# A change to a kernel

A Trainium2 kernel in Tile. Each change is traced through the code before it is run; then its result is given, and at the end why.

## The inputs

From the reference program:

~~~python
D_MODEL = 1024
BATCH = 1
SEQ = 1024
DEPTH = 2
EPS = 1e-6
ROPE_THETA = 10000.0
MASK_VALUE = -1e30
DN_HEADS = 4
DN_DK = 128
DN_DV = 128
DN_CONV = 4
DN_CHUNK = 64
SC_CHANNELS = 512
SC_CONV = 3
HG_HEADS = 4
HG_DK = 128
HG_DV = 128
HG_CHUNK = 64
SWA_PATTERNS = ((128, 1), (512, 4), (2048, 16))
SWA_HEADS = 4
SWA_DH = 128
FFN_HIDDEN = -(-8 * D_MODEL // (3 * 256)) * 256
DN_W = DN_HEADS * DN_DK
DN_VW = DN_HEADS * DN_DV
AB_SPLITS = (2 * DN_W + DN_VW, DN_VW, DN_HEADS, DN_HEADS, SC_CHANNELS, SC_CHANNELS, SC_CHANNELS)
AB_IN = sum(AB_SPLITS)
AB_OUT = DN_VW + SC_CHANNELS
HG_W = HG_HEADS * HG_DK
HG_VW = HG_HEADS * HG_DV
SWA_W = len(SWA_PATTERNS) * SWA_HEADS * SWA_DH
CD_SPLITS = (HG_W, HG_W, HG_VW, HG_VW, SWA_W, SWA_W, SWA_W)
CD_IN = sum(CD_SPLITS)
CD_OUT = HG_VW + SWA_HEADS * SWA_DH
N_EVEN = (DEPTH + 1) // 2
N_ODD = DEPTH // 2
kernel_name = 'hybrid_deltanet_shortconv_hgrn2_dilated_swa'
_drawn_inputs = setup_inputs
def setup_inputs(seed: int = 0) -> dict:
    key = jax.random.key(seed)
    keys = iter(jax.random.split(key, 24))
    f32 = jnp.float32
    def dense(shape, fan_in):
        return jax.random.normal(next(keys), shape, f32) * (fan_in ** -0.5)
    def gain(shape):
        return 1.0 + 0.02 * jax.random.normal(next(keys), shape, f32)
    x = jax.random.normal(next(keys), (BATCH, SEQ, D_MODEL), f32)
    norm_mix_g = gain((DEPTH, D_MODEL))
    norm_ffn_g = gain((DEPTH, D_MODEL))
    norm_final_g = gain((D_MODEL,))
    ab_w_in = dense((N_EVEN, D_MODEL, AB_IN), D_MODEL)
    dn_conv_w = dense((N_EVEN, DN_CONV, 2 * DN_W + DN_VW), DN_CONV)
    dn_a_log = jnp.log(jax.random.uniform(next(keys), (N_EVEN, DN_HEADS), f32, 1.0, 16.0))
    dt = jnp.exp(jax.random.uniform(next(keys), (N_EVEN, DN_HEADS), f32, math.log(1e-3), math.log(1e-1)))
    dn_dt_bias = dt + jnp.log(-jnp.expm1(-dt))
    dn_norm_g = gain((N_EVEN, DN_DV))
    sc_conv_w = dense((N_EVEN, SC_CONV, SC_CHANNELS), SC_CONV)
    ab_w_out = dense((N_EVEN, AB_OUT, D_MODEL), AB_OUT)
    cd_w_in = dense((N_ODD, D_MODEL, CD_IN), D_MODEL)
    hg_lower_bounds = 0.1 * jax.random.normal(next(keys), (N_ODD, HG_W), f32)
    hg_norm_g = gain((N_ODD, HG_DV))
    cd_w_out = dense((N_ODD, CD_OUT, D_MODEL), CD_OUT)
    ffn_w_gate = dense((DEPTH, D_MODEL, FFN_HIDDEN), D_MODEL)
    ffn_w_up = dense((DEPTH, D_MODEL, FFN_HIDDEN), D_MODEL)
    ffn_w_down = dense((DEPTH, FFN_HIDDEN, D_MODEL), FFN_HIDDEN)
    return {'x': x, 'norm_mix_g': norm_mix_g, 'norm_ffn_g': norm_ffn_g, 'norm_final_g': norm_final_g,
            'ab_w_in': ab_w_in, 'dn_conv_w': dn_conv_w, 'dn_a_log': dn_a_log, 'dn_dt_bias': dn_dt_bias,
            'dn_norm_g': dn_norm_g, 'sc_conv_w': sc_conv_w, 'ab_w_out': ab_w_out,
            'cd_w_in': cd_w_in, 'hg_lower_bounds': hg_lower_bounds, 'hg_norm_g': hg_norm_g,
            'cd_w_out': cd_w_out, 'ffn_w_gate': ffn_w_gate, 'ffn_w_up': ffn_w_up, 'ffn_w_down': ffn_w_down}
def setup_inputs(seed=0):
    import zlib
    import numpy as np
    out = dict(_drawn_inputs(seed))
    spreads = {}
    factors = {'norm_ffn_g': 3.262, 'norm_final_g': 2.998, 'dn_norm_g': 7.178, 'hg_norm_g': 8.0}
    for name, (base, spread) in spreads.items():
        noise = np.random.default_rng([zlib.crc32(name.encode()), seed]).standard_normal(out[name].shape)
        drawn = base * np.exp(spread * noise) if base else spread * noise
        out[name] = jnp.asarray(drawn.astype(out[name].dtype))
    for name, factor in factors.items():
        out[name] = (out[name] * factor).astype(out[name].dtype)
    return out
~~~

## The kernel

This version passes the check below. Parts that the changes do not touch are left out, as marked.

~~~python
from contextlib import ExitStack
import numpy as np
import concourse.bass as bass
import concourse.tile as tile
from concourse import mybir
from concourse._compat import with_exitstack
F32 = mybir.dt.float32
F32R = mybir.dt.float32r
I32 = mybir.dt.int32
AF = mybir.ActivationFunctionType
ALU = mybir.AluOpType
PSUM = bass.MemoryType.PSUM
# ... lines 13 to 19 left out
HT = 512
# ... lines 21 to 41 left out
def hybrid_trunk_kernel(ctx: ExitStack, tc: tile.TileContext, x_t, w_all, w_down, w_ba, vecs, c_f, c_i, c_rope, out):
    nc = tc.nc
    V, S, G, T = nc.vector, nc.scalar, nc.gpsimd, nc.tensor
# ... lines 45 to 53 left out
    ring = ctx.enter_context(pool("ring", side="right"))
# ... lines 55 to 80 left out
        return ring.tile([P, 2, DM], F32R, tag="w", name="w", bufs=4)
# ... lines 82 to 85 left out
            raw = ring.tile([P, DM], F32, tag="raw", name="raw", bufs=2)
# ... lines 87 to 108 left out
    def proj(w, hn, order=range(KT), o=None, first=True, last=True, late=False):
# ... lines 110 to 114 left out
        return tuple(p.tile([P, KH, HT], F32R, tag="hn", name=name + "hl"[z], bufs=n) for z in range(2))
# ... lines 116 to 150 left out
        def sums(self, half, cols=ALL, ahead=0):
# ... lines 152 to 217 left out
    class Up:
        def __init__(self, layer, left):
# ... lines 220 to 225 left out
            self.x, self.y, self.z, self.u2, self.g1, self.c22 = {}, {}, {}, {}, {}, {}
# ... lines 227 to 230 left out
        def raw(self, kind, f, spare=False):
            t = self.left.tile([P, DM], F32, tag="spare", name="raw", bufs=1) if spare else \
                ring.tile([P, DM], F32, tag="raw", name="raw", bufs=2)
            dma(t, self.source(kind, f))
            return t
# ... lines 236 to 298 left out
        def p6(self, f, t2):
            self.prod(self.x[f], f, "s2", t2, first=False)
            s = self.u2[f] = self.kept(f < 3, "u2")
# ... lines 302 to 317 left out
        def end12(self, f, b22):
# ... lines 319 to 322 left out
            V.tensor_tensor(h, self.u2.pop(f), z, op=ADD)
# ... lines 324 to 430 left out
                return self.left.tile([P, DM], F32, tag="spare", name="raw", bufs=1)
# ... lines 432 to 434 left out
                return ring.tile([P, DM], F32, tag="raw", name="raw", bufs=2)
# ... lines 436 to 441 left out
                q = (p or hnp).tile([P, KH, HT], F32R, tag="hn", name="hidq", bufs=6 if p else 8)
# ... lines 443 to 478 left out
            weight(0)
            ask_w(spare())
            self.p5(f, t1, psg())
            operand(hx)
            operand(hx)
            self.p7(f, t3)
            self.add22(f)
            weight(1)
            self.combine(f - 1)
            self.ask(f)
            weight(2)
            x = self.bank = psu()
            for k in range(NF // 2):
                w, b = self.lead_w[k // 8], self.lead[k // 2]
                c = slice(k % 8 * P, k % 8 * P + P)
                mm3(x, [(w[:, 0, c], w[:, 1, c], b[:, k % 2, :], b[:, 2 + k % 2, :])], k == 0, k == NF // 2 - 1,
                    skip_group_check=True)
            self.end(f, t4, b22)
        def turn(self, tr, row, b11, b21, hx, close, left, right):
            def sub(eng, dst, x, y):
                eng.tensor_tensor(dst, x, y, op=SUB)
            xa = hx.tile([P, 2, DM], F32, tag="hn", name="xa", bufs=6)
            xu = hx.tile([P, 2, DM], F32R, tag="hn", name="xu", bufs=6)
            for i, kind in enumerate("gu"):
                dma(xa[:, i, :], self.source(kind, 1))
            ga, sa = xa[:, 0, :], xa[:, 1, :]
            w2 = self.raw("g", 2, True)
            u0, g0 = (ring.tile([P, DM], F32, tag="raw", name="raw", bufs=2) for _ in range(2))
            dma(g0, self.source("g", 0))
            dma(u0, self.source("u", 0))
            V.tensor_tensor(sa[:, HT:], sa[:, :HT], sa[:, HT:], op=ADD)
            sub(V, sa[:, :HT], sa[:, HT:], ga[:, :HT])
            split(xu[:, 0, :], xu[:, 1, :], sa)
            self.named(1, xu, "s2", "s1")
            self.part_a(0, g0)
            self.part_a(1, ga)
            self.part_a(2, w2)
            s = self.sums(g0, u0)
            sub(G, u0[:, :HT], g0[:, :HT], u0[:, :HT])
            sub(G, g0[:, HT:], g0[:, HT:], s[:, :HT])
            low = self.prepared(0, s, "s2", "s1")
            self.p1(0, b11)
            low()
            parts = tr.sums(1)
            y = self.y[0] = psg()
            self.prod(y, 0, "a12", b21, last=False, ks=(0,))
            dg = tr.inverse(*parts)
            self.prod(y, 0, "a12", b21, first=False, ks=(1, 2, 3))
            pb = tr.spread(dg)
            self.p1(1, b11)
            self.p2(1, b21, psg())
            self.p1(2, b11)
            self.p2(2, b21, psm())
            tr.short.close()
            self.snaps = left("snaps")
            (a0, b0), (a1, b1) = tr.h[0], tr.h[1]
            lo, hi = slice(0, 2), slice(2, 4)
            t1, b22 = quarter(name="t1"), quarter(name="b22")
            t2, t3, t4 = quarter(hx, "t2"), quarter(hx, "t3"), quarter(hx, "t4")
            self.t12 = t1, t2
            def comb(t, dst, x, y, between=lambda: None):
                for c in (lo, hi):
                    sub(V, dst[:, c, :], x[:, c, :], y[:, c, :])
                    high(t, dst, (c,))
                    if c is lo:
                        between()
            def high(t, src, cs=(lo, hi)):
                for c in cs:
                    S.copy(t[0][:, c, :], src[:, c, :])
            def rest(t, src):
                for c in (lo, hi):
                    sub(V, t[1][:, c, :], src[:, c, :], t[0][:, c, :].bitcast(F32))
            tr.scale(1, row, pb, (0,))
            g = [self.snap(0)]
            low = self.prepared(0, u0, "s3", "a22")
            s = self.left.tile([P, DM], F32, tag="s", name="ws", bufs=1)
            sub(G, s[:, HT:], ga[:, HT:], sa[:, :HT])
            tr.scale(1, row, pb, (1, 2, 3))
            comb(t1, a0, a1, a0)
            low()
# ... lines 559 to 572 stand in the diff
            high(b22, b1)
# ... lines 574 to 589 stand in the diff
            self.right = right("up")
            us = [self.take()]
            self.block_load()
            self.first = [self.hidden()]
            self.p7(0, t3)
            self.add22(0)
            us.append(self.take())
# ... lines 597 to 602 stand in the diff
            low = self.prepared(1, s, None, "s4", us[0])
            low()
            low = self.prepared(2, u2, "s3", "a22", us[1])
            low()
            self.add11(2, g[2])
            self.part(2, w2, None, "s4")
            a, b = self.raw("g", 3), self.raw("u", 3)
            low = self.prepared(3, a, "a11", "a12")
            self.end(0, t4, b22)
            low()
            s = self.sums(a, b)
            self.w3 = a, b, s
            self.gate11(2)
            self.end(1, t4, b22)
            return b22, t3, t4
    class Local(Up):
        def __init__(self, left):
            self.left, self.n = left, 0
            self.qk = {k: dr.tile([2 if k[0] is not None else 4, P, T_LEN], F32, name=f"qk{i}")
                       for i, k in enumerate(PAIRS)}
            self.b12 = dr.tile([P, KH, HT], F32, name="b12")
            self.units = {f: {} for f in range(len(PAIRS) + 1)}
            self.x, self.y, self.z, self.u2, self.g1, self.c22 = {}, {}, {}, {}, {}, {}
            self.snaps = self.right = None
            self.adds, self.stores, self.decays = [], [], {}
        def source(self, kind, f):
            p, h = PAIRS[f]
            base = (4, 0) if p is None else (16 + p * 4, 28 + p * 4)
            return w_all[W_AT["cd", base["gu".index(kind)] + h]]
        def take(self):
            self.n += 1
            if self.n >= 9 and (self.n - 9) % 5 == 0:
                return self.right.tile([P, 2, DM], F32R, tag="w", name="w", bufs=1)
            return unit()
        def kept(self, left, name):
            return self.scratch(name)
        def out(self, f, i, half, tile):
            d = self.qk[PAIRS[f]][i, :, half * HT:(half + 1) * HT]
            self.stores.append(lambda: dma(d, tile))
        def flush(self):
            if self.stores:
                self.stores.pop(0)()
            if self.adds:
                self.adds.pop(0)()
        def turned(self, f):
            return PAIRS[f][0] is not None
        def silu2(self, f, half, d, x):
            th = self.right.tile([P, HT], F32, tag="sw", name="th", bufs=2)
            S.activation(th, x, AF.Tanh, scale=0.5)
            self.flush()
            def add():
                V.scalar_tensor_tensor(d, th, 1.0, x, op0=ADD, op1=MULT)
                self.out(f, 1, half, d)
            self.adds.append(add)
        def bounds(self):
            e, s2 = self.lbe[:, 0:4], self.lbe[:, 4:8]
            raw = vec[:, R_LB:R_LB + 4]
            V.tensor_tensor(e, raw, raw, op=SUB)
            S.activation(e, e, AF.Exp)
            V.reciprocal(s2, e)
            V.tensor_tensor(e, e, s2, op=MULT)
            V.tensor_tensor(self.lb, e, e, op=SUB)
            V.tensor_scalar(self.omlb, self.lb, -1.0, 1.0, op0=MULT, op1=ADD)
        def decay(self, f, step):
            u = f - 4
            if not 0 <= u < 8:
                return
            h, half = divmod(u, 2)
            d = self.qk[None, h][:, :, half * HT:(half + 1) * HT]
            if step == 0:
                x = self.scratch("dx")
                dma(x, d[0])
                self.decays[u] = [x]
                return
            x = self.decays[u][0]
            if step == 1:
                V.tensor_scalar(x, x, -44.0, None, op0=MAX)
            elif step == 2:
                S.activation(x, x, AF.Exp, scale=-1.0)
            elif step == 3:
# ... lines 683 to 759 left out
        def add12(self, f):
            h, z = self.u2.pop(f), self.z[f]
# ... lines 762 to 806 left out
                raws = [self.left.tile([P, DM], F32, tag="spare", name="raw", bufs=1),
                        ring.tile([P, DM], F32, tag="raw", name="raw", bufs=2)]
# ... lines 809 to 846 left out
                self.back = [ring.tile([P, DM], F32, tag="raw", name="raw", bufs=2) for _ in range(2)]
# ... lines 848 to 853 left out
        def early(self, hx):
            def sub(eng, dst, x, y):
                eng.tensor_tensor(dst, x, y, op=SUB)
            xa = hx.tile([P, 2, DM], F32, tag="hn", name="xa", bufs=6)
            xu = hx.tile([P, 2, DM], F32R, tag="hn", name="xu", bufs=6)
            u0, g0 = (ring.tile([P, DM], F32, tag="raw", name="raw", bufs=2) for _ in range(2))
# ... lines 860 to 863 left out
            w2 = self.raw("g", 2, True)
            ga, sa = xa[:, 0, :], xa[:, 1, :]
            self.part_a(0, g0)
            low1 = self.prepared(1, ga, "a11", "a12")
            V.tensor_tensor(sa[:, HT:], sa[:, :HT], sa[:, HT:], op=ADD)
            sub(V, sa[:, :HT], sa[:, HT:], ga[:, :HT])
            split(xu[:, 0, :], xu[:, 1, :], sa)
            self.named(1, xu, "s2", "s1")
            low2 = self.prepared(2, w2, "a11", "a12")
            s = self.sums(g0, u0)
            sub(G, u0[:, :HT], g0[:, :HT], u0[:, :HT])
            sub(G, g0[:, HT:], g0[:, HT:], s[:, :HT])
            low = self.prepared(0, s, "s2", "s1")
            self.begun = ga, sa, w2, u0, g0, (low1, low, low2)
        def turn(self, tr, row, b11, b21, hx, close, left, right):
            def sub(eng, dst, x, y):
                eng.tensor_tensor(dst, x, y, op=SUB)
            ga, sa, w2, u0, g0, lows = self.begun
# ... lines 882 to 902 left out
            def comb(t, dst, x, y, between=lambda: None):
                for c in (lo, hi):
                    sub(V, dst[:, c, :], x[:, c, :], y[:, c, :])
# ... lines 906 to 911 left out
            def rest(t, src):
                for c in (lo, hi):
                    sub(V, t[1][:, c, :], src[:, c, :], t[0][:, c, :].bitcast(F32))
            g = [self.snap(0)]
            low = self.prepared(0, u0, "s3", "a22")
            s = self.left.tile([P, DM], F32, tag="s", name="ws", bufs=1)
            sub(G, s[:, HT:], ga[:, HT:], sa[:, :HT])
# ... lines 919 to 923 left out
            low()
            u1 = self.raw("u", 1)
            tr.scale(1, row, pb, range(KH, KT))
            low = self.prepared(0, g0, None, "s4")
            low()
            u2 = self.raw("u", 2)
            sub(G, u1[:, :HT], ga[:, :HT], u1[:, :HT])
# ... lines 931 to 938 left out
            V.tensor_tensor(sa[:, HT:], u2[:, :HT], u2[:, HT:], op=ADD)
            sub(V, sa[:, :HT], sa[:, HT:], w2[:, :HT])
            low = self.prepared(2, sa, "s2", "s1")
            sub(G, w2[:, HT:], w2[:, HT:], sa[:, :HT])
            sub(G, u2[:, :HT], w2[:, :HT], u2[:, :HT])
            self.p6(0, t2)
            comb(t3, a1, b1, a1, low)
# ... lines 946 to 948 left out
            low = self.prepared(1, u1, "s3", "a22")
            self.p6(2, t2)
            comb(t4, b0, b0, a0, low)
# ... lines 952 to 970 left out
            low = self.prepared(1, s, None, "s4", us)
            low()
# ... lines 973 to 976 left out
            self.part(2, u2, "s3", "a22")
# ... lines 978 to 980 left out
            self.part(2, w2, None, "s4")
# ... lines 982 to 999 left out
            raw = ring.tile([P, DM], F32, tag="raw", name="raw", bufs=2)
# ... lines 1001 to 1006 left out
            q = p.tile([P, KH, HT], F32R, tag="hn", name="hidq", bufs=b)
# ... lines 1008 to 1136 left out
    def mixer_ab(hn, rb, hp, tr, first, later, second, close, wba, steps):
# ... lines 1138 to 1160 left out
        sums = psm()
# ... lines 1162 to 1200 left out
        os3.append(proj(wk(wvz, 0), hn[0], (0, 1), last=False))
        u, raw = later
# ... lines 1203 to 1205 left out
        proj(wk(wvz, 0), hn[0], (2,), os3[2], first=False, last=False)
        r = tr.inverse(*parts)
        proj(wk(wvz, 0), hn[0], (3, 4, 5), os3[2], first=False, last=False)
        pb = tr.spread(r)
        proj(wk(wvz, 0), hn[0], (6, 7), os3[2], first=False)
# ... lines 1211 to 1224 left out
        proj(wk(wqk, 1), hn[1], range(1, KT), early[1, 1], first=False)
# ... lines 1226 to 1228 left out
        with ExitStack() as es:
# ... lines 1230 to 1492 left out
            def delta(yd, xd, load_al, load_cx):
# ... lines 1494 to 1566 left out
                def values(c):
# ... lines 1568 to 1571 left out
                    u2 = None
                    if c < 7:
                        u2 = bt("u2", bufs=1)
                        V.tensor_tensor(u2, v4(pu), hb(sca["cu"][:, c, :]), op=MULT)
                    u = bt("u", bufs=1)
                    S.copy(u, v4(pu))
                    uu[c] = u, u2
                def state(c):
                    cx, sp_, u2 = cxs[c], sts[c], uu[c][1]
                    p2 = psm()
                    for h in range(4):
                        T.matmul(p2[:, h * P:(h + 1) * P], cx[:, h, 0:P], u2[:, h, :], start=True, stop=True)
# ... lines 1584 to 2132 left out
    w0, w1 = ((unit(), ring.tile([P, DM], F32, tag="raw", name="raw", bufs=2)) for _ in range(2))
# ... lines 2134 to 2141 left out
    hn = [[quarter(), quarter()] for _ in range(NH)]
# ... lines 2143 to 2147 left out
        V.scalar_tensor_tensor(lo, x, g, hi.bitcast(F32), op0=MULT, op1=SUB)
# ... lines 2149 to 2161 left out
        u, raw = unit(), ring.tile([P, DM], F32, tag="raw", name="raw", bufs=2)
# ... lines 2163 to 2186 left out
        u, raw = w
# ... lines 2188 to 2197 left out
    ring.tile([P, 24], F32, name="pad")
# ... lines 2199 to 2283 left out
        hn, residual = nxt, hd[1]
# ... lines 2285 to 2347 left out
~~~

## The check

Each version is built for the chip and then run in the instruction-level simulator with its race detector on. The run must end, and the outputs must be finite and agree with the reference within bounds. A version can fail by a data race, a semaphore race, a deadlock, NaN or inf, wrong values, a read of memory that it has not written, or a refusal by the build. The simulator fills memory that was never written with NaN and refuses most reads of bytes that still belong to an earlier tile. Tile gives a tile its slot at its first write; tiles of one tag take their slots in the order in which the code first writes them, while other ready work may be reordered; a deadlock over slots is found when the kernel is built.

## Change 1, to the kernel above

~~~diff
--- before.py
+++ after.py
@@ -559,14 +559,13 @@
             u1 = self.raw("u", 1)
             tr.scale(1, row, pb, range(KH, KT))
             low = self.prepared(0, g0, None, "s4")
-            low()
-            u2 = self.raw("u", 2)
-            sub(G, u1[:, :HT], ga[:, :HT], u1[:, :HT])
             rest(t1, a0)
             self.p5(0, t1, psm())
             self.p5(1, t1, psm())
             g.append(self.snap(1))
             comb(t2, a0, b1, a0)
+            low()
+            u2 = self.raw("u", 2)
             rest(t2, a0)
             self.add11(0, g[0])
             g.append(self.snap(2))
@@ -574,16 +573,16 @@
             V.tensor_tensor(sa[:, HT:], u2[:, :HT], u2[:, HT:], op=ADD)
             sub(V, sa[:, :HT], sa[:, HT:], w2[:, :HT])
             low = self.prepared(2, sa, "s2", "s1")
-            sub(G, w2[:, HT:], w2[:, HT:], sa[:, :HT])
-            sub(G, u2[:, :HT], w2[:, :HT], u2[:, :HT])
             self.p6(0, t2)
             comb(t3, a1, b1, a1, low)
             self.p6(1, t2)
+            sub(V, u1[:, :HT], ga[:, :HT], u1[:, :HT])
             rest(t3, a1)
             self.p5(2, t1, psg())
             low = self.prepared(1, u1, "s3", "a22")
             self.p6(2, t2)
             comb(t4, b0, b0, a0, low)
+            sub(V, w2[:, HT:], w2[:, HT:], sa[:, :HT])
             rest(t4, b0)
             rest(b22, b1)
             close()
@@ -597,6 +596,7 @@
             self.right.tile([P, 32], F32, name="pad")
             self.p7(1, t3)
             self.add22(1)
+            sub(V, u2[:, :HT], w2[:, :HT], u2[:, :HT])
             self.add11(1, g[1])
             self.gate11(0)
             self.gate11(1)
~~~

### Trace

1. Hunks in order.
   - Hunk 1: `low()` for `g0` and `u2 = self.raw("u", 2)` move below `comb(t2, a0, b1, a0)`. The GpSimd subtraction on `u1` goes. Ring tag "raw" (2 slots) and one "w" unit are touched.
   - Hunk 2: the GpSimd subtractions on `w2[:, HT:]` and `u2[:, :HT]` go. The `u1` one returns on Vector before `rest(t3, a1)`, and the `w2` one on Vector between `comb(t4, ...)` and `rest(t4, b0)`. Tiles `xa` (views `ga`, `sa`), `w2` and the hx tag "hn" (6 slots) are touched.
   - Hunk 3: the `u2` subtraction returns on Vector after `self.add22(1)`.

2. Does the "raw" tag still turn over? First writes run `g0`, `u0`, `u1`, `u2`, then `a`, `b`. `u1` needs one free slot. `u0` is last read by the `low()` after `comb(t1, a0, a1, a0)`, before the load of `u1`. `u2` needs the slot of `g0`, whose last reader is the moved `low()`, and `u2 = self.raw("u", 2)` stands right after it. Nothing printed between the two old positions takes a "raw" tile. `a, b` need `u1` and `u2`: `u1` ends with the `low` inside `comb(t4, ..., low)`, `u2` with the `low()` after `prepared(2, u2, ...)`, both earlier in the text. The turnover holds.

3. Does anything use the "s4" unit of `f = 0` before the delayed `low()` fills it? The steps between are `rest(t1, a0)`, `p5(0)`, `p5(1)`, `snap(1)` and `comb(t2)`. The body of `p5` is left out. The operand naming is Winograd's: `t1` pairs with "s1", and "s1" for `f = 0` came from `prepared(0, s, "s2", "s1")`, whose low ran early. "s4" goes with `b22`, which first enters at `self.end(0, t4, b22)`, far below. The order of `prepared` calls (g0, sa, u1, ws, u2) is unchanged, so the "w" units are first written in the same order. No early consumer shows.

4. Are the values the same?
   - `u1`: first half must become `ga[:HT] - u1[:HT]` before `prepared(1, u1, "s3", "a22")`. The new line stands before `rest(t3, a1)`, then `p5(2)`, then `prepared`. `ga` is not rewritten; the write to `sa` touches the other half of `xa`.
   - `w2`: second half is `w2[HT:] - sa[:HT]`. `sa[:HT]` was set from `sa[:, HT:]` and `w2[:, :HT]`, and nothing printed writes it again before the moved line. The consumer is `self.part(2, w2, None, "s4")`.
   - `u2`: `w2[:HT] - u2[:HT]`. The sum `u2[:, :HT] + u2[:, HT:]` was read into `sa` first; `w2[:HT]` is never changed by the `w2` line, which writes only `HT:`. The consumer `prepared(2, u2, ..., us[1])` comes after.
   All three agree with the old results.

5. Does the longer life of `xa` block hx? The tag has 6 slots of 8 KiB: `xa`, `xu`, then `t2`, `t3`, `t4`, two tiles each, eight in all. `t2[0]`, `t2[1]`, `t3[0]`, `t3[1]` bring the count to 6, so the `t4` pair needs the slots of `xu` and `xa`. `xu` holds "s2" and "s1" of `f = 1`, last read by `p6(1, t2)`, which precedes `comb(t4)`. So `t4[0]`, first written by the Scalar copy in `comb(t4)`, can take that slot. `xa` is now last read by the `w2` subtraction, after `comb(t4)`. `t4[1]` is first written by `rest(t4, b0)`, after it. Each release stands before the write that needs it.

6. Suppose `t4[0]` drew the slot of `xa` instead. The copy would wait for the `w2` subtraction on Vector, which needs `sa` and `w2` only. The Vector subtractions of `comb(t4)` write `b0` and do not read `t4[0]`, and `low` reads `u1` and its unit. No cycle forms.

7. Legality: the three subtractions are two-input fp32 SBUF operations, full partitions from the same start quadrant, so the hang condition the Trainium skill gives for two inputs in different quadrants does not arise. In-place output coincides exactly with one input, and `tensor_tensor` has no 2-port mode by the same skill, so the half-splitting overlap does not apply. Cross-engine order is Tile's, from tile accesses.

8. `close()` and `right("up")` now precede the `u2` line. It reads `w2` from `self.left` and `u2` from `ring`; both are used after `close()` anyway, by `prepared(2, u2, ...)` and `part(2, w2, ...)`. No released bytes are touched.

9. Weighing: the riskiest new access is the read of `sa[:, :HT]` after `comb(t4)`, closed by `rest(t4, b0)` standing below it and by `xu` being free after `p6(1, t2)`. No fault was followed to a failure; the forecast is a pass.

Verdict before the run: it passes the check (chance of passing: 86 in 100).

### Result

The version passed the check.

## Why change 1 passed

A near version deadlocked:

~~~text
DeadlockException: Deadlock detected!
Tile raw_5082 (needed by I-5083, InstDMACopy from kernel.py::234) is waiting for a slot of tag 'spare' of pool 'sums' (bufs=1); all of that tag's slots are held by raw_4639.
Tile t4l_4778 (needed by I-4920, InstTensorTensor from kernel.py::499) is waiting for a slot of tag 'hn' of pool 'hx' (bufs=6); all of that tag's slots are held by t2h_4773, t2l_4774, t3h_4775, t3l_4776, t4h_4777, xa_4635.
Tile raw_4979 (needed by I-4980, InstDMACopy from kernel.py::234) is waiting for a slot of tag 'raw' (without tag= or offset=, a tile's tag is its name) of pool 'ring' (bufs=2); all of that tag's slots are held by raw_4802, raw_4977.
[cut]
~~~

From that version to this one:

~~~diff
--- before.py
+++ after.py
@@ -560,5 +560,4 @@
             tr.scale(1, row, pb, range(KH, KT))
             low = self.prepared(0, g0, None, "s4")
-            u2 = self.raw("u", 2)
             rest(t1, a0)
             self.p5(0, t1, psm())
@@ -567,4 +566,5 @@
             comb(t2, a0, b1, a0)
             low()
+            u2 = self.raw("u", 2)
             rest(t2, a0)
             self.add11(0, g[0])
@@ -583,4 +583,5 @@
             self.p6(2, t2)
             comb(t4, b0, b0, a0, low)
+            sub(V, w2[:, HT:], w2[:, HT:], sa[:, :HT])
             rest(t4, b0)
             rest(b22, b1)
@@ -596,5 +597,4 @@
             self.p7(1, t3)
             self.add22(1)
-            sub(V, w2[:, HT:], w2[:, HT:], sa[:, :HT])
             sub(V, u2[:, :HT], w2[:, :HT], u2[:, :HT])
             self.add11(1, g[1])
~~~

The easiest place to break is tag "hn" of pool `hx`, with 6 slots. `xa`, `xu` and the pairs `t2`, `t3`, `t4` make eight tiles, so the `t4` pair must reuse the slots of `xu` and `xa`. `xa` lives as long as its view `sa` is read. Its last printed reader is `sub(V, w2[:, HT:], w2[:, HT:], sa[:, :HT])`, which the passing version puts before `rest(t4, b0)`, the first writer of the second `t4` tile.

The near version had that line after `self.add22(1)`, behind `rest(t4, b0)`. Its message shows the result: t4l_4778 waits for a slot held by t2h, t2l, t3h, t3l, t4h and xa_4635. So t4h had already replaced `xu`, and only the `xa` slot was missing. The spare tile also waits on raw_4639, likely `w2`, which the same delayed line uses.

The moved `u2` load is not the likely cause. raw_4977 and raw_4979 have ids above I-4920, the `t4` write, so they are likely the later `a` and `b`; `u2` had its slot by then.

The deciding rule here, one slot per live tile with the last reader on Vector ahead of the next first write on Vector, comes from the code and the message. Why the builder did not hoist the data-independent subtraction is not shown.

On a chip. No chip run of this version is shown, and a pass in the simulator leaves that open.

The trace in hindsight. Step 5 decided it: eight "hn" tiles over six slots, `xu` freed by `p6(1, t2)`, `xa` freed by the `w2` subtraction before `rest(t4, b0)`. The near message confirms its slot count, with t4h holding a slot and t4l asking for that of xa.

Step 6 looked at what stands ahead of the `w2` subtraction on Vector, the subtractions of `comb(t4)` and `low`, and none of these needs the slot of `xa`; the near version's late subtraction also needed only `sa` and `w2`, but it stood behind `rest(t4, b0)`, and the build deadlocked. The case that step 6 supposes was not run. Step 3 rested on left-out bodies; the pass settles its values and order for the simulator.

To carry over. When a subtraction that is the last reader of a tile is moved later in the code on an engine whose order is fixed, as by `tc.manual_schedule`, count the live tiles of that tile's tag and check that the moved line still stands before that engine's first write of the tile that needs its slot, even where no data ties the two.
